# A change to a kernel

A Trainium2 kernel in Tile. Each change is traced through the code before it is run; then its result is given, and at the end why.

## The inputs

From the reference program:

~~~python
D_MODEL = 1024
BATCH = 1
SEQ = 2048
DEPTH = 1
CHUNK = 64
N_BRANCH = 4
BRANCH = D_MODEL // N_BRANCH
D_MIX = N_BRANCH * BRANCH
EPS = 1e-6
CONV_A_WIDTH = 3
CONV_A_GROUPS = 4
GLA_HEADS = 4
GLA_DK = BRANCH // 2
GLA_DV = BRANCH
GLA_GATE_RANK = 16
GLA_TAU = 16.0
POOL_WINDOWS = (2, 4, 8, 16)
POOL_GROUP = BRANCH // len(POOL_WINDOWS)
SSD_HEAD_DIM = 64
SSD_HEADS = BRANCH // SSD_HEAD_DIM
SSD_GROUPS = 2
SSD_STATE = 128
SSD_CONV = 4
SSD_XBC = BRANCH + 2 * SSD_GROUPS * SSD_STATE
PROJ_SPLITS = (BRANCH, BRANCH, BRANCH, BRANCH,
               GLA_DK, GLA_DK, GLA_DV, GLA_GATE_RANK, GLA_DV,
               BRANCH, BRANCH,
               BRANCH, SSD_XBC, SSD_HEADS)
D_PROJ = sum(PROJ_SPLITS)
kernel_name = 'hybrid_parallel_conv_gla_pool_ssd'
_first_inputs = setup_inputs
_narrow_inputs = setup_inputs
~~~

The reference program's inputs, by name, type and shape:

~~~text
x: float32 [1, 2048, 1024]
norm_w: float32 [1, 1024]
w_in: float32 [1, 1024, 3348]
conv_a_w: float32 [1, 3, 256]
gla_gate_w: float32 [1, 16, 128]
gla_gate_b: float32 [1, 128]
gla_norm_w: float32 [1, 64]
pool_w: float32 [1, 4, 64, 64]
pool_scale: float32 [1, 256]
ssd_conv_w: float32 [1, 4, 768]
ssd_conv_b: float32 [1, 768]
ssd_dt_bias: float32 [1, 4]
ssd_a_log: float32 [1, 4]
ssd_d: float32 [1, 4]
ssd_norm_w: float32 [1, 256]
w_out: float32 [1, 1024, 1024]
final_norm_w: float32 [1024]
~~~

## The kernel

This version passes the check below. Parts that the changes do not touch are left out, as marked.

~~~python
from contextlib import ExitStack
import numpy as np
import concourse.bass as bass
import concourse.tile as tile
from concourse import mybir
from concourse._compat import with_exitstack
F32 = mybir.dt.float32
F32R = mybir.dt.float32r
I32 = mybir.dt.int32
AF = mybir.ActivationFunctionType
ALU = mybir.AluOpType
PSUM = bass.MemoryType.PSUM
DRAM = bass.MemoryType.DRAM
P = 128
D = 1024
SEQ = 2048
KD = D // P
KH = KD // 2
CH = 64
SEG = 1024
NSEG = SEQ // SEG
HALF = 512
TT = SEG // P
NCS = SEG // CH
# ... lines 25 to 32 stand in the diff
OFF = dict(a_h=0, a_b=256, a_c=512, a_z=768, q=1024, k=1152, v=1280, lr=1536, g_z=1552,
           p_u=1808, p_z=2064, s_z=2320, xs=2576, B=2832, C=3088, dt=3344)
PAIRS = ('qk', 'B', 'xs', 'C', 'a_h', 'a_c', 'a_b', 'a_z', 'p_u', 'p_z')
BLOCKS = [b for n in PAIRS if n != 'p_u' for b in ((('q', 0), ('k', 0)) if n == 'qk' else ((n, 0), (n, 1)))]
NBLK = len(BLOCKS)
PC = {}
_n = 0
for _name, _w in (('caw', 6), ('psc', 2), ('scw', 24), ('scb', 6), ('gnw', 1), ('snw', 2), ('dtb', 4), ('alog', 4),
                  ('dsk', 4), ('iw', 2), ('icnt', 32), ('up', 1), ('hm', 4), ('ind', 2), ('id', P), ('msk', P)):
    PC[_name] = _n
    _n += _w
NPAR = _n
# ... lines 45 to 51 stand in the diff
    ps = ctx.enter_context(tc.tile_pool(name="ps", bufs=4))
    pkv = ctx.enter_context(tc.tile_pool(name="pkv", bufs=1))
    pg = ctx.enter_context(tc.tile_pool(name="pg", bufs=NG))
    psm = ctx.enter_context(tc.tile_pool(name="psm", bufs=2))
    dr = ctx.enter_context(tc.tile_pool(name="dr", bufs=1, space=DRAM))
    ps_acc = ctx.enter_context(tc.tile_pool(name="ps_acc", bufs=4, space=PSUM))
    ps_tr = ctx.enter_context(tc.tile_pool(name="ps_tr", bufs=2, space=PSUM))
    ps_up = ctx.enter_context(tc.tile_pool(name="ps_up", bufs=2, space=PSUM))
    uid = [0]
    def nm(s):
        uid[0] += 1
        return f"{s}_{uid[0]}"
    def acc():
        return ps_acc.tile([P, 512], F32, tag="acc", name=nm("acc"))
    def tr(n="tr"):
        return ps_tr.tile([P, 512], F32, tag="tr", name=nm(n))
    def gen(n="g"):
        return pg.tile([P, 528], F32, tag="g", name=nm(n))
    def wt(n, dtype=F32R):
        return pw.tile([P, 512], dtype, tag="w", name=nm(n))
    def ht(n):
        return ph.tile([P, KH, HALF], F32R, tag="h", name=nm(n))
    def s8(n, shape):
        return ps.tile(shape, F32, tag="s", name=nm(n))
# ... lines 76 to 78 left out
    for _ in range(NWARM):
        pe.matmul(wp_[:, 0:256], lhsT=wz_[:, 0:P], rhs=wz_[:, 0:256], start=True, stop=True)
    nwt = cp.tile([P, KD], F32, name="nwt")
# ... lines 82 to 87 left out
    def pcol(name, i=0, n=1):
        return prm[:, PC[name] + i:PC[name] + i + n]
# ... lines 90 to 100 left out
    szd = dr.tile([SEQ // P, P, 512], F32, name="szd")
    wd = dr.tile([2, P, D], F32, name="wd")
    def rsqrt(ssq, inv, n, v=None):
        y = psm.tile([P, 16], F32, tag="ny", name=nm("ny"))[:, :n]
        a = psm.tile([P, 16], F32, tag="na", name=nm("na"), bufs=1)[:, :n]
        if v is None:
            v = psm.tile([P, 16], F32, tag="nv", name=nm("nv"), bufs=1)[:, :n]
            vec.tensor_scalar(v, ssq, inv, EPS, ALU.mult, ALU.add)
        vec.tensor_single_scalar(a.bitcast(I32), v.bitcast(I32), 1, ALU.logical_shift_right)
        vec.tensor_scalar(y.bitcast(I32), a.bitcast(I32), -1, 0x5f3759df, ALU.mult, ALU.add)
        for c in (3.0, 12.0, 768.0):
            if n == 1:
                vec.scalar_tensor_tensor(a, y, v, y, ALU.mult, ALU.mult)
            else:
                vec.tensor_tensor(a, y, v, ALU.mult)
                vec.tensor_tensor(a, a, y, ALU.mult)
            vec.scalar_tensor_tensor(y, a, c, y, ALU.subtract, ALU.mult)
        return y
    def split(raw, hi, lo):
        act.copy(hi, raw)
        vec.tensor_sub(lo, raw, hi.bitcast(F32))
    def split_w(raw, n=512):
        hi, lo = wt("wh")[:, :n], wt("wl")[:, :n]
        split(raw, hi, lo)
        return hi, lo
    queue = []
    chunks = [None]
    prep_ = [None]
    side = [None]
# ... lines 130 to 136 stand in the diff
            e[0] -= 1
            if e[0] <= 0:
                queue.remove(e)
                e[1]()
    def drain(g):
        if isinstance(g, list):
            slot, g = g, g[0]
            slot[0] = None
        for _ in g or ():
            pass
    def prep7(load, w7):
# ... lines 148 to 173 stand in the diff
            ks = slice(k * P, (k + 1) * P)
            for i, (a, b) in enumerate(((wh, hl), (wh, hh), (wl, hh))):
                pe.matmul(o[:, cs], lhsT=a[:, ks], rhs=b[:, k, cs], start=start and k == 0 and i == 0,
                          stop=k == KH - 1 and i == 2, skip_group_check=True)
# ... lines 178 to 211 stand in the diff
    def copy_(dst, o):
        act.copy(dst, o)
    def ev_copy(dst):
        return lambda o: act.copy(dst, o)
    def split_h(raw, k0=0, k1=KH, pair_=None):
        hi, lo = pair_ or (ht("hh"), ht("hl"))
        split(raw[:, k0:k1, :], hi[:, k0:k1, :], lo[:, k0:k1, :])
        return hi, lo
    def split_quarter(raw):
# ... lines 221 to 241 left out
    def row_scale(hf, rt):
        ssq = psm.tile([P, 4, 2], F32, tag="ssq", name=nm("ssq"))
        for j in range(4):
            for h in range(2):
                xk = gen("xk")[:, :512]
                sp.dma_start(xk, xtok[hf * 4 + j][:, h * 512:(h + 1) * 512])
                act.activation(xk, xk, AF.Square, accum_out=ssq[:, j, h:h + 1])
        sm = psm.tile([P, 4], F32, tag="sm", name=nm("sm"))
        vec.tensor_tensor(sm, ssq[:, :, 0], ssq[:, :, 1], ALU.add)
        rstd = rsqrt(sm, 1.0 / D, 4)
        vec.tensor_single_scalar(rt, rstd, 1.0 / RS, ALU.mult)
    def along_rows(cols):
        tp = tr()
        for j in range(4):
            pe.matmul(tp[:, j * P:(j + 1) * P], lhsT=cols[:, j:j + 1].to_broadcast([P, P]), rhs=ident,
                      start=True, stop=True)
        rb = gen("rb")[:, :512]
# ... lines 259 to 278 stand in the diff
        for j in range(4):
            pe.transpose(lp[0:16, j * P:(j + 1) * P], kv[:, f * 4 + j, 256:272], ident)
        rst = pg.tile([P, 528], F32R, tag="g", name=nm("rst"))[0:96, :512]
        pool.memset(rst.bitcast(F32), 1.0)
        act.copy(rst[0:16, :], lp[0:16, :])
        vec.tensor_sub(rst[32:48, :], lp[0:16, :], rst[0:16, :].bitcast(F32))
        act.copy(rst[64:80, :], lp[0:16, :])
        return rst
    def gate_decay(rsts, aG, es):
        ts_ = []
        after = None
        for rst in rsts:
# ... lines 291 to 293 left out
            after = act.activation(t, gp, AF.Abs)
            ts_.append((t, gp))
        with tc.issue_after(after.ins):
            after = act.preload_act_table_set("natural_log_exp_and_others")
        with tc.issue_after(after.ins):
# ... lines 299 to 302 left out
            for f, (t, gp) in enumerate(ts_):
                t3 = t.rearrange("p (c t) -> p c t", c=8)
# ... lines 305 to 314 left out
    def dt_chain(kv, wt_, aD):
        def t32(n):
            return psm.tile([P, TT, 4], F32, tag=n, name=nm(n), bufs=1)
        x, e, r, m, s2 = t32("d0"), t32("d1"), t32("d2"), t32("d3"), t32("d4")
# ... lines 319 to 331 left out
        vec.scalar_tensor_tensor(x, m, -1.0, ea.unsqueeze(1).to_broadcast([P, TT, 4]), ALU.mult, ALU.mult)
        later(2, lambda: dt_decay(x, m, wt_, aD))
    def dt_decay(x, m, wt_, aD):
        xf = x.rearrange("p a b -> p (a b)")
        sx = tr()
        pe.matmul(sx[:, 0:32], lhsT=msk, rhs=xf, start=True, stop=True)
        act.activation(wt_.rearrange("p a b -> p (a b)"), sx[:, 0:32], AF.Exp)
        vec.tensor_tensor(wt_, wt_, m, ALU.mult)
        tp = tr()
        for par_ in range(2):
# ... lines 342 to 348 stand in the diff
                pe.transpose(tp[:, j * P:(j + 1) * P], t[:, j * P:(j + 1) * P], ident)
            fn(tp)
# ... lines 351 to 362 stand in the diff
                    pe.matmul(o[h * 32:(h + 1) * 32, 0:CH], lhsT=kt[r, tt, h * 32:(h + 1) * 32],
                              rhs=kv[r, tt, h * CH:(h + 1) * CH], start=True, stop=True)
            for r, o in zip(rows, up):
                for g in range(2):
                    pe.matmul(o[:, CH + g * P:CH + (g + 1) * P], lhsT=bt[r, tt, g, :],
                              rhs=wx[r, g * P:(g + 1) * P], start=True, stop=True)
            return up
        def outputs(tt, st):
            oy = tr("oy")
            tok = [slice((2 * tt + i) * CH, (2 * tt + i + 1) * CH) for i in range(2)]
# ... lines 373 to 382 left out
        def advance(tt, i, up):
            c = 2 * tt + i
            vec.scalar_tensor_tensor(sg, sg, aG[:, c:c + 1], up[:, 0:CH], ALU.mult, ALU.add)
            sb = psm.tile([P, 4, CH], F32, tag="sb", name=nm("sb"))
            pool.tensor_tensor(sb, sg.unsqueeze(1).to_broadcast([P, 4, CH]),
                               pcol('hm', 0, 4).unsqueeze(2).to_broadcast([P, 4, CH]), ALU.mult)
            so = state['sd']
            sn = psm.tile([P, 256], F32, tag="sd", name=nm("sd"), bufs=2)
            vec.tensor_tensor(sn.rearrange("p (h c) -> p h c", h=4), so.rearrange("p (h c) -> p h c", h=4),
                              aD[:, i, tt, :].unsqueeze(2).to_broadcast([P, 4, CH]), ALU.mult)
            vec.tensor_tensor(sn, sn, up[:, CH:CH + 256], ALU.add)
# ... lines 394 to 433 stand in the diff
                pe.transpose(tp[:, b * P:(b + 1) * P], kv[:, tt, b * P:(b + 1) * P], ident)
            for b in range(2):
                pe.transpose(tp[:, (2 + b) * P:(3 + b) * P], xs[:, tt, b * P:(b + 1) * P], ident)
            y = gen("y")[:, :512]
            act.activation(y[:, 0:256], tp[:, 0:256], AF.Copy, scale=pcol('gnw'))
            for b in range(2):
                act.activation(y[:, (2 + b) * P:(3 + b) * P], tp[:, (2 + b) * P:(3 + b) * P], AF.Copy,
                               scale=pcol('snw', b))
# ... lines 442 to 450 stand in the diff
    QS = ((0, 0), (0, 1), (1, 0), (1, 1))
    def ssd_conv(s, name, i0, fin):
        xin = {q: gen("xin") for q in QS}
        body = {q: xin[q][:, 3:515] for q in QS}
        def conv(j, f):
            i = i0 + j
            x = xin[j, f]
            vec.tensor_copy(x[:, 0:3], xin[j, 0][:, 512:515] if f else halo_x[:, i, :])
            if f and s + 1 < NSEG:
                vec.tensor_copy(halo_x[:, i, :], x[:, 512:515])
            t = gen("t")[:, :512]
# ... lines 462 to 468 stand in the diff
        def ev21(o):
            act.copy(body[1, 0], o)
# ... lines 471 to 485 stand in the diff
        return ev_copy(q[:, 0:HALF]), lambda o: key(0, o), q[:, HALF:SEG], kd[1], copy_, copy_, done
    hs = {}
    def a_pair(s, name):
        if name == 'a_h':
            hs.update({q: gen("ah")[:, :512] for q in QS})
            return ev_copy(hs[0, 0]), ev_copy(hs[1, 0]), hs[0, 1], hs[1, 1], copy_, copy_, lambda j: None
        if name == 'a_c':
            us = {q: gen("u") for q in QS}
            body = {q: us[q][:, 2:514] for q in QS}
            def conv(j, f, o=None):
                u, t = us[j, f], hs[j, f]
                vec.tensor_copy(u[:, 0:2], us[j, 0][:, 512:514] if f else halo_u[:, j, :])
                vec.tensor_tensor(body[j, f], body[j, f] if o is None else o, t, ALU.mult)
# ... lines 499 to 511 stand in the diff
            if name == 'a_z':
                act.activation(b[q], b[q] if o is None else o, AF.Silu)
                o = None
            vec.tensor_tensor(hs[q], b[q] if o is None else o, hs[q], ALU.mult)
            if name == 'a_z':
                spill(s, q[1], q[0], hs[q])
        def done(j):
            if j != 1:
                mul((1, 1) if j == 0 else (0, 1))
        return lambda o: mul((0, 0), o), lambda o: mul((1, 0), o), b[0, 1], b[1, 1], copy_, copy_, done
    means = {}
    def pu_pair(s):
        xs_ = {q: gen("X") for q in QS}
        body = {q: xs_[q][:, 16:528] for q in QS}
        def win(j, f):
            X = xs_[j, f]
            vec.tensor_copy(X[:, 0:16], xs_[j, 0][:, 512:528] if f else halo_p[:, j, :])
            if f and s + 1 < NSEG:
                vec.tensor_copy(halo_p[:, j, :], X[:, 512:528])
            A = means[j, f] = gen("A")
            B = gen("B")
            if j == 0:
                vec.tensor_tensor(A[:, 14:528], X[:, 14:528], X[:, 13:527], ALU.add)
                vec.scalar_tensor_tensor(B[:, 16:528], A[:, 14:526], pcol('up'), A[:, 16:528], ALU.mult, ALU.add)
            else:
                vec.tensor_tensor(A[:, 2:528], X[:, 2:528], X[:, 1:527], ALU.add)
                vec.tensor_tensor(B[:, 4:528], A[:, 4:528], A[:, 2:526], ALU.add)
                vec.tensor_tensor(A[:, 8:528], B[:, 8:528], B[:, 4:524], ALU.add)
                vec.scalar_tensor_tensor(B[:, 16:528], A[:, 8:520], pcol('up'), A[:, 16:528], ALU.mult, ALU.add)
            if s == 0 and f == 0:
                vec.tensor_tensor(A[:, 0:16], B[:, 16:32], pcol('icnt', 16 * j, 16), ALU.mult)
            vec.scalar_tensor_tensor(A[:, 16:528], B[:, 16:528], pcol('iw', j), X[:, 16:528], ALU.mult, ALU.subtract)
            if s == 0 and f == 0:
                vec.tensor_sub(A[:, 16:32], A[:, 0:16], X[:, 16:32])
        def ev11(o):
            act.copy(body[0, 0], o)
            win(0, 0)
        def ev21(o):
            act.copy(body[1, 0], o)
# ... lines 551 to 559 stand in the diff
        def mul(q, o=None):
            j, f = q
            act.activation(b[q], b[q] if o is None else o, AF.Silu)
            vec.scalar_tensor_tensor(b[q], means[q][:, 16:528], pcol('psc', j), b[q], ALU.mult, ALU.mult)
            spill(s, f, 4 + j, b[q])
        def done(j):
            if j != 1:
                mul((1, 1) if j == 0 else (0, 1))
        return lambda o: mul((0, 0), o), lambda o: mul((1, 0), o), b[0, 1], b[1, 1], copy_, copy_, done
# ... lines 569 to 583 left out
    def quarter(f, h):
        return raws.setdefault((f, h), s8("xq", [P, KH, HALF]))
    std = {}
    def prep_first(f, k0, k1, n):
        h = k0 // KH
        raw = quarter(f, h)
        if (f, h) not in std:
            std[f, h] = (ht("hh"), ht("hl"))
        for k in range(k0, k1, n):
            ks = slice(k % KH, k % KH + n)
            sp.dma_start(raw[:, ks, :], xT[f, :, k:k + n, :])
            for c in range(k, k + n):
                if c % 2 and f == 0 and c > 1:
                    act.activation(raw[:, c % KH, :], raw[:, c % KH, :], AF.Copy, scale=nwt[:, c:c + 1])
# ... lines 598 to 607 stand in the diff
        return split_w(raw)
    wk = []
    for k0, k1, n in ((0, 1, 1), (1, 2, 1), (2, 3, 1), (3, 4, 1), (4, 6, 2), (6, 8, 2)):
        prep_first(0, k0, k1, n)
        wk += [load_kv(k) for k in range(k0, k1)]
    sp.dma_start(prm, par)
    act.activation(ea, pcol('alog', 0, 4), AF.Exp)
    gst = cp.tile([96, P], F32R, name="gst")
    gw3 = gen()[0:96, 0:P]
    sp.dma_start(gw3, gw)
# ... lines 618 to 637 stand in the diff
        for k in range(0, KH, 2):
            split_h(raw, k, k + 2, dst[i])
            yield 1
    def diff(eng, o, x, y, op=ALU.subtract):
        for k in range(0, KH, 2):
            eng.tensor_tensor(o[:, k:k + 2, :], x[:, k:k + 2, :], y[:, k:k + 2, :], op)
            yield 1
# ... lines 645 to 656 stand in the diff
            for f in range(2):
                rb = along_rows(rt[:, f, :])
                for h in range(2):
                    for k in range(0, KH, 2):
                        r = quarter(f, h)[:, k:k + 2, :]
                        vec.tensor_tensor(r, r, rb.unsqueeze(1).to_broadcast([P, 2, HALF]), ALU.mult)
                        yield 1
            for n, r in (('b11', b11), ('b21', b21), ('b22', b22)):
                yield from split_gen(H, n, r)
# ... lines 666 to 668 left out
        yield from diff(pool, b12, b12, b22)
        yield from diff(vec, b22, b22, b11, ALU.add)
        yield from split_gen(H, 't2', b22)
        yield from diff(pool, b21, b21, b22)
        for n, r in (('t1', b11), ('t3', b12), ('t4', b21)):
            yield from split_gen(H, n, r)
    def wout_gen(H):
        b11, b12, b21, b22 = [quarter(c, h) for h in range(2) for c in range(2)]
        yield from split_gen(H, 'b11', b11)
# ... lines 678 to 691 stand in the diff
        aD = psm.tile([P, 2, TT, 4], F32, tag="aD", name=nm("aD"), bufs=1)
        wt_ = psm.tile([P, TT, 4], F32, tag="wt", name=nm("wt"), bufs=1)
        es, rsts = [], []
        H = {}
        for f in range(2):
            if f and s == 0:
                for k in range(0, KD, 2):
# ... lines 699 to 710 left out
            if f == 0:
                if s:
                    drain(half_gen(1))
            later(3, lambda f=f: rsts.append(gate(f, kv)))
        later(6, lambda: gate_decay(rsts, aG, es))
        later(7, lambda: dt_chain(kv, wt_, aD))
        wzt = [load_z(k) for k in range(KD)]
        side[0] = rows_gen(s, H)
        def spill_z(i, o):
            z = gen("z")[:, :512]
            act.copy(z, o)
            sp.dma_start(szd[s * TT + i], z)
        for tt in range(4):
# ... lines 724 to 731 stand in the diff
            spill_z(4 + i, o[i])
        drain(side)
# ... lines 734 to 747 stand in the diff
            transposed(t, lambda tp: act.copy(xs[:, f * 4:f * 4 + 4, j * P:(j + 1) * P],
                                              tp.rearrange("p (a b) -> p a b", a=4)))
        def fin_C(j, f, t):
            act.activation(cc[:, j, f * HALF:(f + 1) * HALF], t, AF.Silu)
        def after_chunks(tt):
            if tt % 4 == 3:
                later(1, lambda: gate_outputs(s, tt // 4, kv, xs, rt))
        def consumers(name):
            if name == 'qk':
                return qk_pair(q, kt, es)
            if name in ('B', 'xs', 'C'):
                i0, fin = dict(B=(2, fin_B), xs=(0, fin_xs), C=(4, fin_C))[name]
                return ssd_conv(s, name, i0, fin)
            if name == 'p_u':
                return pu_pair(s)
            if name == 'p_z':
                return pz_pair(s)
# ... lines 765 to 798 stand in the diff
        sp.dma_start(fw[c], fnw[:, c * 512:(c + 1) * 512].to_broadcast([P, 512]))
        vec.tensor_single_scalar(fw[c], fw[c], 1.0 / RS, ALU.mult)
    def square(r, x, sq, i, cs=slice(0, 512)):
        act.activation(x[:, cs], r, AF.Square, accum_out=sq[:, i:i + 1])
        if i == 0:
            vec.tensor_scalar(sq[:, 3:4], sq[:, 0:1], 1.0 / D, EPS, ALU.mult, ALU.add)
        else:
            vec.scalar_tensor_tensor(sq[:, 3:4], sq[:, i:i + 1], 1.0 / D, sq[:, 3:4], ALU.mult, ALU.add)
    def emit(tt, r, sq):
        rs = rsqrt(None, None, 1, v=sq[:, 3:4])
        for c in range(2):
            cs = slice(c * 512, (c + 1) * 512)
            vec.scalar_tensor_tensor(r[:, cs], r[:, cs], rs, fw[c], ALU.mult, ALU.mult)
            sp.dma_start(out[tt, :, cs], r[:, cs])
    def load_x(tt):
        xk = []
        for c in range(2):
            x = gen("xk")[:, :512]
            sp.dma_start(x, xtok[tt][:, c * 512:(c + 1) * 512])
            xk.append(x)
        return xk
# ... lines 820 to 856 stand in the diff
    c = np.ascontiguousarray
    x0 = np.asarray(x)[0]
    a = {}
    a['xtok'] = c(x0.reshape(SEQ // P, P, D))
    a['xT'] = c(x0.reshape(SEQ // HALF, HALF, KD, P).transpose(0, 3, 2, 1))
    w = np.asarray(w_in)[0]
    wk = np.concatenate([w[:, OFF['v']:OFF['lr'] + 16], w[:, OFF['dt']:OFF['dt'] + 4]], axis=1)
    a['wkv'] = c(wk.reshape(KD, P, KVN).transpose(1, 0, 2).reshape(P, KD * KVN))
    a['wpu'] = c(w[:, OFF['p_u']:OFF['p_u'] + 256].T.reshape(2, P, D))
# ... lines 866 to 886 left out
    for g, win in enumerate(WINS):
# ... lines 888 to 913 left out
def kernel(**inputs):
# ... lines 915 to 918 left out
    args = {k: nc.dram_tensor(f"in_{k}", v.shape, mybir.dt.from_np(v.dtype), kind="ExternalInput").ap()
# ... lines 920 to 925 left out
~~~

## The check

Each version is built for the chip and then run in the instruction-level simulator with its race detector on. The run must end, and the outputs must be finite and agree with the reference within bounds. A version can fail by a data race, a semaphore race, a deadlock, NaN or inf, wrong values, a read of memory that it has not written, or a refusal by the build. The simulator fills memory that was never written with NaN and refuses most reads of bytes that still belong to an earlier tile. Tile gives a tile its slot at its first write; tiles of one tag take their slots in the order in which the code first writes them, while other ready work may be reordered; a deadlock over slots is found when the kernel is built.

## Change 1, to the kernel above

~~~diff
--- before.py
+++ after.py
@@ -25,8 +25,8 @@
 EPS = 1e-6
 RS = -8192.0
 NWARM = 4
-NW = 20
-NG = 10
+NW = 18
+NG = 12
 TPT = 3
 WINS = (2, 4, 8, 16)
 KVN = 276
@@ -45,7 +45,25 @@
 @with_exitstack
 def tile_hybrid_trunk(ctx: ExitStack, tc: tile.TileContext, xtok, xT, wkv, wch, wpu, wz, wo, pw_, nw, par, gw, fnw, out):
     nc = tc.nc
-    vec, act, pe, sp, pool = nc.vector, nc.scalar, nc.tensor, nc.sync, nc.gpsimd
+    strict = [False]
+    class Ordered:
+        def __init__(self, eng):
+            self.eng, self.last = eng, None
+        def __getattr__(self, name):
+            def call(*args, **kw):
+                f = getattr(self.eng, name)
+                if not strict[0]:
+                    self.last = None
+                    return f(*args, **kw)
+                if self.last is None:
+                    r = f(*args, **kw)
+                else:
+                    with tc.issue_after(self.last):
+                        r = f(*args, **kw)
+                self.last = r.ins
+                return r
+            return call
+    vec, act, pe, sp, pool = [Ordered(e) for e in (nc.vector, nc.scalar, nc.tensor, nc.sync, nc.gpsimd)]
     cp = ctx.enter_context(tc.tile_pool(name="cp", bufs=1))
     ph = ctx.enter_context(tc.tile_pool(name="ph", bufs=14))
     pw = ctx.enter_context(tc.tile_pool(name="pw", bufs=NW))
@@ -130,7 +148,7 @@
     def later(n, fn):
         queue.append([n, fn])
     def tick():
-        for g in (chunks, prep_, side):
+        for g in (chunks, prep_, side, side):
             if g[0] is not None and next(g[0], 0) == 0:
                 g[0] = None
         for e in list(queue):
@@ -148,26 +166,19 @@
         a11, a12, a21, a22 = [wt("wr", F32) for _ in range(4)]
         load(a11, a12, a21, a22)
         yield 1
-        w7.append(split_w(a11))
+        w7['a11'] = split_w(a11)
         s1 = wt("ws", F32)
         pool.tensor_add(s1, a21, a22)
         s2 = wt("ws", F32)
         pool.tensor_add(s2, s1, a11)
-        yield 1
-        w7.append(split_w(s2))
         pool.tensor_add(a21, a21, a11)
         yield 1
-        w7.append(split_w(a12))
-        yield 1
-        w7.append(split_w(a21))
+        w7['a12'] = split_w(a12)
         pool.tensor_add(a12, a12, s2)
         yield 1
-        w7.append(split_w(s1))
-        yield 1
-        w7.append(split_w(a22))
-        yield 1
-        w7.append(split_w(a12))
-        yield 1
+        for n, r in (('s2', s2), ('s1', s1), ('s3', a21), ('a22', a22), ('s4', a12)):
+            w7[n] = split_w(r)
+            yield 1
     def mm12(o, w, h, start, cs=slice(0, 512)):
         (wh, wl), (hh, hl) = w, h
         for k in range(KH):
@@ -178,34 +189,34 @@
     ahead = [None]
     def first7(w7, H):
         a = acc()
-        mm12(a, w7[0], H['b11'], True)
+        mm12(a, w7['a11'], H['b11'], True)
         ahead[0] = a
-        tick()
     def pair7(w7, H, ev11, ev21, d12, d22, cp2, cp3, done, after=None):
         a = ahead[0]
         b = acc()
         act.activation(b, a, AF.Copy, scale=-1.0)
-        mm12(b, w7[1], H['t2'], False)
+        mm12(b, w7['s2'], H['t2'], False)
         cp2(d12, b)
         tick()
-        mm12(a, w7[2], H['b21'], False)
+        mm12(a, w7['a12'], H['b21'], False)
         ev11(a)
         tick()
-        mm12(b, w7[3], H['t3'], False)
+        e = acc()
+        mm12(e, w7['s1'], H['t1'], True)
+        tick()
+        mm12(b, w7['s3'], H['t3'], False)
         cp3(d22, b)
-        tick()
-        e = acc()
-        mm12(e, w7[4], H['t1'], True)
         vec.tensor_sub(d22, d22, e)
         done(0)
         tick()
-        mm12(b, w7[5], H['t4'], False)
+        if after is not None:
+            after()
+            tick()
+        mm12(b, w7['a22'], H['t4'], False)
         ev21(b)
         done(1)
         tick()
-        if after is not None:
-            after()
-        mm12(e, w7[6], H['b22'], False)
+        mm12(e, w7['s4'], H['b22'], False)
         vec.tensor_sub(d12, e, d12)
         done(2)
         tick()
@@ -259,20 +270,19 @@
         act.copy(rb, tp)
         return rb
     def fold_pu(j):
-        wt_ = [wt("wr", F32) for _ in range(2)]
-        for h in range(2):
-            sp.dma_start(wt_[h], wpu[j][:, h * 512:(h + 1) * 512])
         mix = gen("mix")[:, :P]
         sp.dma_start(mix, pw_[j])
         def fold(h):
+            wu = gen("wu")[:, :512]
+            sp.dma_start(wu, wpu[j][:, h * 512:(h + 1) * 512])
             tp = tr()
             for i in range(4):
-                pe.matmul(tp[:, i * P:(i + 1) * P], lhsT=wt_[h][:, i * P:(i + 1) * P], rhs=mix, start=True, stop=True)
+                pe.matmul(tp[:, i * P:(i + 1) * P], lhsT=wu[:, i * P:(i + 1) * P], rhs=mix, start=True, stop=True)
             raw = gen("fw")[:, :512]
             act.copy(raw, tp)
             sp.dma_start(wd[j][:, h * 512:(h + 1) * 512], raw)
         later(2, lambda: fold(0))
-        later(4, lambda: fold(1))
+        later(3, lambda: fold(1))
     last_exp = [None]
     def gate(f, kv):
         lp = tr()
@@ -342,7 +352,7 @@
             pe.matmul(tp[:, par_ * 32:par_ * 32 + 32], lhsT=pcol('ind', par_).to_broadcast([P, P]), rhs=xf,
                       start=True, stop=True)
         last_exp[0] = act.activation(aD.rearrange("p a b c -> p (a b c)"), tp[:, 0:64], AF.Exp)
-    def transposed(t, fn, lag=4):
+    def transposed(t, fn, lag=2):
         def go():
             tp = tr()
             for j in range(4):
@@ -351,12 +361,13 @@
         later(lag, go)
     def chunk_loop(kv, kt, q, aG, aD, bt, xs, wt_, cc, after):
         rows = (slice(0, CH), slice(CH, P))
-        def update(tt):
-            wx = psm.tile([P, 4, CH], F32, tag="wx", name=nm("wx"), bufs=2)
+        def inputs(tt):
+            wx = psm.tile([P, 4, CH], F32, tag="wx", name=nm("wx"), bufs=1)
             x4 = xs[:, tt, :].rearrange("p (h c) -> p h c", h=4)
             pool.tensor_tensor(wx, x4, wt_[:, tt, :].unsqueeze(2).to_broadcast([P, 4, CH]), ALU.mult)
             pool.tensor_tensor(x4, x4, pcol('dsk', 0, 4).unsqueeze(2).to_broadcast([P, 4, CH]), ALU.mult)
-            wx = wx.rearrange("p h c -> p (h c)")
+            return wx.rearrange("p h c -> p (h c)")
+        def update(tt, wx):
             up = [ps_up.tile([P, 512], F32, tag="up", name=nm("up")) for _ in range(2)]
             for r, o in zip(rows, up):
                 for h in range(4):
@@ -394,40 +405,50 @@
             state['sd'] = sn
             return sb.rearrange("p a b -> p (a b)"), sn
         st = None
+        wx = inputs(0)
+        yield 1
         for tt in range(TT):
             if tt:
                 outputs(tt - 1, st)
-            ups = update(tt)
+            yield 1
+            ups = update(tt, wx)
+            if tt + 1 < TT:
+                wx = inputs(tt + 1)
             st = [advance(tt, i, ups[i]) for i in range(2)]
-            for _ in range(TPT):
-                yield 1
+            yield 1
+        yield 1
         outputs(TT - 1, st)
     def gate_outputs(s, f, kv, xs, rt):
         ts4 = range(f * 4, f * 4 + 4)
         so = psm.tile([P, 4, 4], F32, tag="so", name=nm("so"), bufs=1)
         sy = psm.tile([P, 4], F32, tag="sy", name=nm("sy"))
-        szs = []
-        for i, tt in enumerate(ts4):
+        ro = []
+        szs = {}
+        def squares(i, tt):
             sq = gen("sq")[:, :256]
             act.activation(sq, kv[:, tt, 0:256], AF.Square)
             vec.tensor_reduce(so[:, i, :], sq.rearrange("p (h c) -> p h c", h=4), mybir.AxisListType.X, ALU.add)
-        ro = rsqrt(so.rearrange("p a b -> p (a b)"), 1.0 / CH, 16)
-        vec.tensor_single_scalar(ro, ro, 1.0 / RS, ALU.mult)
+        def scales_():
+            ro.append(rsqrt(so.rearrange("p a b -> p (a b)"), 1.0 / CH, 16))
+            vec.tensor_single_scalar(ro[0], ro[0], 1.0 / RS, ALU.mult)
+        def fetch(i, tt):
+            szs[i] = gen("sz")[:, :512]
+            sp.dma_start(szs[i], szd[s * TT + tt])
         def gated(i, tt):
-            sz = gen("sz")[:, :512]
-            sp.dma_start(sz, szd[s * TT + tt])
+            sz = szs[i]
             act.activation(sz, sz, AF.Silu, scale=1.0 if s else rt[:, f, i:i + 1])
             oc = kv[:, tt, 0:256]
             o4 = oc.rearrange("p (h c) -> p h c", h=4)
-            vec.tensor_tensor(o4, o4, ro[:, 4 * i:4 * i + 4].unsqueeze(2).to_broadcast([P, 4, CH]), ALU.mult)
+            vec.tensor_tensor(o4, o4, ro[0][:, 4 * i:4 * i + 4].unsqueeze(2).to_broadcast([P, 4, CH]), ALU.mult)
             vec.tensor_tensor(oc, oc, sz[:, 0:256], ALU.mult)
             vec.tensor_tensor(xs[:, tt, :], xs[:, tt, :], sz[:, 256:512], ALU.mult)
-            act.activation(sz[:, 256:512], xs[:, tt, :], AF.Square, accum_out=sy[:, i:i + 1])
+        def sums(i, tt):
+            act.activation(szs[i][:, 256:512], xs[:, tt, :], AF.Square, accum_out=sy[:, i:i + 1])
         def finish():
             ry = rsqrt(sy, 1.0 / 256, 4)
             for i, tt in enumerate(ts4):
                 vec.tensor_scalar(xs[:, tt, :], xs[:, tt, :], ry[:, i:i + 1], 1.0 / RS, ALU.mult, ALU.mult)
-                later(1 + i, lambda tt=tt: to_mix(tt))
+                later(3 + i, lambda tt=tt: to_mix(tt))
         def to_mix(tt):
             tp = tr()
             for b in range(2):
@@ -442,9 +463,13 @@
             y3 = y.rearrange("p (b n) -> p b n", b=4)
             sp.dma_start(yd[s * TT + tt, :, 2:4, :], y3[:, 0:2, :])
             sp.dma_start(yd[s * TT + tt, :, 6:8, :], y3[:, 2:4, :])
+        later(3, scales_)
         for i, tt in enumerate(ts4):
-            later(1 + i, lambda i=i, tt=tt: gated(i, tt))
-        later(6, finish)
+            later(1 + i // 2, lambda i=i, tt=tt: squares(i, tt))
+            later(2 + i, lambda i=i, tt=tt: fetch(i, tt))
+            later(4 + i, lambda i=i, tt=tt: gated(i, tt))
+            later(5 + i, lambda i=i, tt=tt: sums(i, tt))
+        later(9, finish)
     def spill(s, f, blk, y):
         t0 = s * TT + f * 4
         sp.dma_start(yd[t0:t0 + 4, :, blk, :].rearrange("t p n -> p t n"), y.rearrange("p (t n) -> p t n", t=4))
@@ -462,7 +487,7 @@
             act.activation(t, x[:, 3:515], AF.Identity, bias=pcol('scb', i), scale=pcol('scw', 4 * i + 3))
             for k in (2, 1, 0):
                 vec.scalar_tensor_tensor(t, x[:, k:k + 512], pcol('scw', 4 * i + k), t, ALU.mult, ALU.add)
-            fin(j, f, t)
+            later(1, lambda: fin(j, f, t))
         def ev11(o):
             act.copy(body[0, 0], o)
             conv(0, 0)
@@ -471,15 +496,15 @@
             conv(1, 0)
         def done(j):
             if j == 1:
-                conv(1, 1)
+                later(2, lambda: conv(1, 1))
             elif j == 2:
-                conv(0, 1)
+                later(2, lambda: conv(0, 1))
         return ev11, ev21, body[0, 1], body[1, 1], copy_, copy_, done
     def qk_pair(q, kt, es):
         kd = [gen("kd")[:, :512] for _ in range(2)]
         def key(f, o):
             vec.tensor_tensor(kd[f], o, es[f], ALU.mult)
-            transposed(kd[f], lambda tp: act.copy(kt[:, f * 4:f * 4 + 4, :], tp.rearrange("p (a b) -> p a b", a=4)))
+            transposed(kd[f], lambda tp: act.copy(kt[:, f * 4:f * 4 + 4, :], tp.rearrange("p (a b) -> p a b", a=4)), 2)
         def done(j):
             if j == 0:
                 key(1, kd[1])
@@ -499,13 +524,15 @@
                 if f and s + 1 < NSEG:
                     vec.tensor_copy(halo_u[:, j, :], u[:, 512:514])
                 act.activation(t, u[:, 2:514], AF.Copy, scale=pcol('caw', 3 * j + 2))
-                for k in (1, 0):
-                    vec.scalar_tensor_tensor(t, u[:, k:k + 512], pcol('caw', 3 * j + k), t, ALU.mult, ALU.add)
+                def taps():
+                    for k in (1, 0):
+                        vec.scalar_tensor_tensor(t, u[:, k:k + 512], pcol('caw', 3 * j + k), t, ALU.mult, ALU.add)
+                later(1, taps)
             def done(j):
                 if j == 1:
-                    conv(1, 1)
+                    later(1, lambda: conv(1, 1))
                 elif j == 2:
-                    conv(0, 1)
+                    later(1, lambda: conv(0, 1))
             return (lambda o: conv(0, 0, o), lambda o: conv(1, 0, o), body[0, 1], body[1, 1], copy_, copy_, done)
         b = {q: gen("b")[:, :512] for q in QS if q[1] or name == 'a_z'}
         def mul(q, o=None):
@@ -551,9 +578,9 @@
             win(1, 0)
         def done(j):
             if j == 1:
-                win(1, 1)
+                later(2, lambda: win(1, 1))
             elif j == 2:
-                win(0, 1)
+                later(2, lambda: win(0, 1))
         return ev11, ev21, body[0, 1], body[1, 1], copy_, copy_, done
     def pz_pair(s):
         b = {q: gen("pz")[:, :512] for q in QS}
@@ -598,10 +625,12 @@
                 else:
                     vec.tensor_scalar_mul(raw[:, c % KH, :], raw[:, c % KH, :], nwt[:, c:c + 1])
             split_h(raw, k % KH, k % KH + n, std[f, h])
-    def load_kv(k):
+    def fetch_kv(k):
         raw = wt("wr", F32)[:, :KVN]
         sp.dma_start(raw, wkv[:, k * KVN:(k + 1) * KVN])
-        return split_w(raw, KVN)
+        return raw
+    def load_kv(k):
+        return split_w(fetch_kv(k), KVN)
     def load_z(k):
         raw = wt("wr", F32)
         sp.dma_start(raw, wz[k])
@@ -618,20 +647,30 @@
     vec.tensor_copy(gst, gw3)
     vec.tensor_sub(gst[64:96, :], gw3[64:96, :], gst[64:96, :].bitcast(F32))
     scales = {}
+    def ahead_of(n, loads, uses):
+        for i in range(len(uses) + n):
+            if i < len(loads):
+                loads[i]()
+            if i >= n:
+                uses[i - n]()
+                yield 1
     def next_rows(s):
-        for f in range(2):
-            rb = along_rows(scales[2 * s + f])
-            for h in range(2):
-                raw = quarter(f, h)
-                for k in range(0, KH, 2):
-                    sp.dma_start(raw[:, k:k + 2, :], xT[2 * s + f, :, h * KH + k:h * KH + k + 2, :])
-                    for c in (k, k + 1):
-                        vec.scalar_tensor_tensor(raw[:, c, :], raw[:, c, :], nwt[:, h * KH + c:h * KH + c + 1], rb,
-                                                 ALU.mult, ALU.mult)
-                    yield 1
+        rb = {}
+        def load(f, h, k):
+            if h == 0 and k == 0:
+                rb[f] = along_rows(scales[2 * s + f])
+            sp.dma_start(quarter(f, h)[:, k:k + 2, :], xT[2 * s + f, :, h * KH + k:h * KH + k + 2, :])
+        def use(f, h, k):
+            raw = quarter(f, h)
+            for c in (k, k + 1):
+                vec.scalar_tensor_tensor(raw[:, c, :], raw[:, c, :], nwt[:, h * KH + c:h * KH + c + 1], rb[f],
+                                         ALU.mult, ALU.mult)
+        parts = [(f, h, k) for f in range(2) for h in range(2) for k in (0, 2)]
+        return ahead_of(2, [lambda q=q: load(*q) for q in parts], [lambda q=q: use(*q) for q in parts])
     def next_wout():
         for c, h in ((0, 0), (1, 0), (1, 1), (0, 1)):
             sp.dma_start(quarter(c, h), wo[c, h])
+            yield 1
             yield 1
     def split_gen(dst, i, raw):
         dst[i] = (ht("hh"), ht("hl"))
@@ -645,12 +684,15 @@
     def chain(*gs):
         for g in gs:
             yield from g
+    def pause(n):
+        for _ in range(n):
+            yield 1
     def half_gen(f):
         return chain(*[split_gen(std, (f, h), quarter(f, h)) for h in range(2)])
     def kv_gen(wk):
-        for k in range(KD):
-            wk.append(load_kv(k))
-            yield 1
+        raws_ = []
+        return ahead_of(3, [lambda k=k: raws_.append(fetch_kv(k)) for k in range(KD)],
+                        [lambda k=k: wk.append(split_w(raws_[k], KVN)) for k in range(KD)])
     def rows_gen(s, H):
         b11, b12, b21, b22 = [quarter(f, h) for h in range(2) for f in range(2)]
         if s == 0:
@@ -678,14 +720,14 @@
         yield from diff(vec, b11, b11, b12)
         t2 = pkv.tile([P, KH, HALF], F32, tag="kv", name=nm("t2"))
         yield from diff(vec, t2, b22, b11, ALU.add)
-        yield from diff(pool, b12, b12, b22)
+        drain(diff(pool, b12, b12, b22))
         yield from split_gen(H, 't2', t2)
         yield from split_gen(H, 'b21', b21)
-        yield from diff(pool, b21, b21, t2)
-        for n, r in (('t3', b12), ('t1', b11), ('t4', b21), ('b22', b22)):
+        drain(diff(pool, b21, b21, t2))
+        for n, r in (('t1', b11), ('t3', b12), ('t4', b21), ('b22', b22)):
             yield from split_gen(H, n, r)
     wk_next = []
-    w7_next = []
+    Hw = {}
     for s in range(NSEG):
         kv = pkv.tile([P, TT, KVN], F32, tag="kv", name=nm("kv"))
         aG = psm.tile([P, NCS], F32, tag="aG", name=nm("aG"), bufs=1)
@@ -724,8 +766,14 @@
             o = acc()
             block_tok([std[0, 0], std[0, 1]], tt, wzt, o)
             spill_z(tt, o)
-        w7 = []
+        w7 = {}
         prep_[0] = prep7(load_pair(PAIRS[0]), w7)
+        if s + 1 < NSEG:
+            fold_pu(0)
+            later(3, lambda: fold_pu(1))
+            for f in range(2):
+                scales[2 * s + 2 + f] = psm.tile([P, 4], F32, tag="rt2", name=nm("rt2"))
+                later(2 + 3 * f, lambda f=f: row_scale(2 * s + 2 + f, scales[2 * s + 2 + f]))
         o = [acc() for _ in range(4)]
         outer4([std[1, 0], std[1, 1]], wzt, 512, o)
         for i in range(4):
@@ -734,14 +782,14 @@
         drain(prep_)
         std.clear()
         raws.clear()
+        strict[0] = True
         kq = s8("kq", [P, 2, SEG])
         kt, q = kq[:, 0, :].rearrange("p (t c) -> p t c", t=TT), kq[:, 1, :]
         bt = s8("bt", [P, TT, 2, P])
+        cc = s8("cc", [P, 2, SEG])
         xs = s8("xs", [P, TT, 256])
-        cc = s8("cc", [P, 2, SEG])
         def fin_B(j, f, t):
-            with tc.issue_after(last_exp[0].ins):
-                act.activation(t, t, AF.Silu)
+            act.activation(t, t, AF.Silu)
             transposed(t, lambda tp: act.copy(bt[:, f * 4:f * 4 + 4, j, :], tp.rearrange("p (a b) -> p a b", a=4)))
         def fin_xs(j, f, t):
             act.activation(t, t, AF.Silu)
@@ -765,34 +813,29 @@
             return a_pair(s, name)
         first7(w7, H)
         for n, name in enumerate(PAIRS):
-            w_next, wk, Hw = [], [], {}
+            w_next, wk = {}, []
             if n + 1 < len(PAIRS):
                 prep_[0] = prep7(load_pair(PAIRS[n + 1]), w_next)
             elif s + 1 < NSEG:
                 prep_[0] = kv_gen(wk)
             else:
                 prep_[0] = prep7(load_rows(0), w_next)
-            if name == 'a_h':
-                chunks[0] = chunk_loop(kv, kt, q, aG, aD, bt, xs, wt_, cc, after_chunks)
+            if w_next is not None and not (n + 1 == len(PAIRS) and s + 1 < NSEG):
+                next(prep_[0])
+            if name == 'C':
+                later(3, lambda: chunks.__setitem__(0, chunk_loop(kv, kt, q, aG, aD, bt, xs, wt_, cc, after_chunks)))
+            if name == 'a_z':
                 if s + 1 < NSEG:
-                    later(1, lambda: fold_pu(0))
-                    later(6, lambda: fold_pu(1))
-            if name == 'a_c' and s + 1 < NSEG:
-                for f in range(2):
-                    scales[2 * s + 2 + f] = psm.tile([P, 4], F32, tag="rt2", name=nm("rt2"))
-                    later(1 + 4 * f, lambda f=f: row_scale(2 * s + 2 + f, scales[2 * s + 2 + f]))
-            if name == 'p_u':
-                side[0] = next_rows(s + 1) if s + 1 < NSEG else next_wout()
-            if name == 'p_z':
-                drain(side)
-                side[0] = half_gen(0) if s + 1 < NSEG else wout_gen(Hw)
+                    later(6, lambda: side.__setitem__(0, chain(next_rows(s + 1), pause(8), half_gen(0))))
+                else:
+                    later(6, lambda: side.__setitem__(0, chain(next_wout(), pause(2), wout_gen(Hw))))
             def after():
-                drain(prep_)
-                if w_next:
-                    first7(w_next, H if n + 1 < len(PAIRS) else Hw)
-            pair7(w7, H, *consumers(name), after=after)
+                first7(w_next, H if n + 1 < len(PAIRS) else Hw)
+            pair7(w7, H, *consumers(name), after=after if n + 1 < len(PAIRS) or s + 1 == NSEG else None)
+            drain(prep_)
             w7 = w_next
         drain(side)
+        strict[0] = s + 1 == NSEG
     NTT = SEQ // P
     fw = [gen("fw")[:, :512] for _ in range(2)]
     for c in range(2):
@@ -820,37 +863,52 @@
     def sqt():
         return psm.tile([P, 4], F32, tag="sq", name=nm("sq"), bufs=4)
     H = Hw
+    class Rows:
+        def __init__(self, tt):
+            self.tt = tt
+            self.x = [load_x(tt + i) for i in range(2)]
+            self.sq = [sqt() for _ in range(2)]
+        def take(self):
+            r2 = s8("r2", [P, 2, D])
+            self.rows = [r2[:, i, :] for i in range(2)]
+            self.r = [[r2[:, i, c * 512:(c + 1) * 512] for c in range(2)] for i in range(2)]
+        def ev11(self, o):
+            vec.tensor_tensor(self.r[0][0], o, self.x[0][0], ALU.add)
+            square(self.r[0][0], self.x[0][0], self.sq[0], 0)
+        def ev21(self, o):
+            vec.tensor_tensor(self.r[1][0], o, self.x[1][0], ALU.add)
+            square(self.r[1][0], self.x[1][0], self.sq[1], 1)
+        def cp2(self, d, o):
+            vec.scalar_tensor_tensor(d, o, 1.0, self.x[0][1], ALU.mult, ALU.subtract)
+        def cp3(self, d, o):
+            vec.tensor_tensor(d, o, self.x[1][1], ALU.add)
+        def done(self, j):
+            if j == 0:
+                square(self.r[1][1], self.x[1][1], self.sq[1], 0)
+            elif j == 1:
+                later(2, lambda: emit(self.tt + 1, self.rows[1], self.sq[1]))
+            else:
+                square(self.r[0][1], self.x[0][1], self.sq[0], 1)
+                if self.tt + 2 < NTT:
+                    later(3, lambda: emit(self.tt, self.rows[0], self.sq[0]))
+                else:
+                    emit(self.tt, self.rows[0], self.sq[0])
+    rows = Rows(0)
     for tt in range(0, NTT, 2):
-        w_next = []
+        w_next = {}
+        nxt = []
         if tt + 2 < NTT:
             prep_[0] = prep7(load_rows(tt + 2), w_next)
-        r2 = s8("r2", [P, 2, D])
-        xa, xb = load_x(tt), load_x(tt + 1)
-        sa, sb_ = sqt(), sqt()
-        r = [[r2[:, i, c * 512:(c + 1) * 512] for c in range(2)] for i in range(2)]
-        def ev11(o):
-            vec.tensor_tensor(r[0][0], o, xa[0], ALU.add)
-            square(r[0][0], xa[0], sa, 0)
-        def ev21(o):
-            vec.tensor_tensor(r[1][0], o, xb[0], ALU.add)
-            square(r[1][0], xb[0], sb_, 1)
-            emit(tt + 1, r2[:, 1, :], sb_)
-        def cp2(d, o):
-            vec.scalar_tensor_tensor(d, o, 1.0, xa[1], ALU.mult, ALU.subtract)
-        def cp3(d, o):
-            vec.tensor_tensor(d, o, xb[1], ALU.add)
-        def done(j):
-            if j == 0:
-                square(r[1][1], xb[1], sb_, 0)
-            elif j == 2:
-                square(r[0][1], xa[1], sa, 1)
-                emit(tt, r2[:, 0, :], sa)
-        def after():
-            drain(prep_)
-            if w_next:
-                first7(w_next, H)
-        pair7(w7, H, ev11, ev21, r[0][1], r[1][1], cp2, cp3, done, after=after)
+            next(prep_[0])
+            later(3, lambda: nxt.append(Rows(tt + 2)))
+        rows.take()
+        pair7(w7, H, rows.ev11, rows.ev21, rows.r[0][1], rows.r[1][1], rows.cp2, rows.cp3, rows.done,
+              after=(lambda: first7(w_next, H)) if tt + 2 < NTT else None)
+        drain(prep_)
         w7 = w_next
+        rows = nxt[0] if nxt else None
+    while queue:
+        tick()
 def _pack(x, norm_w, w_in, conv_a_w, gla_gate_w, gla_gate_b, gla_norm_w, pool_w, pool_scale, ssd_conv_w, ssd_conv_b,
           ssd_dt_bias, ssd_a_log, ssd_d, ssd_norm_w, w_out, final_norm_w):
     f = np.float32
~~~

### Trace

1. Diff in order.
- NW 20→18 (tag "w"), NG 10→12 (tag "g").
- `Ordered` wraps the five engines. With `strict[0]` set, each instruction is issued after the previous one on that engine.
- `tick` steps `side` twice.
- prep7 stores by name, splits a12 before s2.
- pair7 computes e earlier and puts `after` before the a22 product.
- fold_pu loads through "g".
- chunk_loop splits off `inputs`; wx goes to bufs=1.
- gate_outputs is spread over ticks.
- conv, win and taps are deferred by `later`.
- kv_gen and next_rows load ahead. wout_gen is reordered, and Hw is one dict.
- The chunk loop starts in C, and side starts in a_z.
- The output loop becomes `Rows`.

2. Space. "w" loses 2·2048 = 4096 B and "g" gains 2·2112 = 4224 B, so +128 B. wx loses one 1024 B buffer. The net is down, so no refusal comes from there.

3. Can 18 "w" slots hang a strict queue? A pair starts with 14 tiles less the a11 pair consumed by first7, so 12; `next(prep_[0])` adds 4 raws: 16. Tick 1 follows the s2 product: 10 old + 4 raws + 2 halves − 1 + s1 + s2 = 17. Tick 2: 8 old + 7 + 2 = 17. Tick 3: 6 old + 9 + 2 = 17, then 16. Tick 4: 4 old + 10 + 2 = 16, then 15. Tick 5 comes after first7 frees 2: 13 + 2 = 15. Ticks 6 and 7 peak at 14 and 13. It ends at 12 as it began. kv_gen at p_z: tick 1 has 10 + 4 raws + 2 = 16, and the drain peaks at 14 + 1 + 2 = 17. Before the pairs, 16 wzt tiles and 4 raws exceed 18, but `strict` is off there and outer4 reads wzt without needing the raws. 18 suffices.

4. Is every named weight there before use? After one `next`, tick 1 makes a11; `after` runs before tick 5, so `first7(w_next, ...)` finds it. s4 appears at tick 7, and `drain(prep_)` closes any rest before `w7 = w_next`. The last s=0 pair has no `after`, and next segment calls first7 itself.

5. pair7 values. b = −a + s2·t2 is copied to d12; b += s3·t3 goes to d22, less e = s1·t1; b += a22·t4 is ev21; e += s4·b22, and d12 = e − d12. Only order moved. PSUM: b, e and the next a are three of 4 acc tiles, each its own bank, so e's `start` clears no other group. The PSUM page's written-bits matter for b, seeded by ScalarE. The four z accumulators (512-column spills) use all four banks just before, and later matmuls write 512 columns, so the bits are set.

6. Does the chunk loop read ahead of its producers? `later(3, ...)` sets it in the queue phase of C tick 3, so inputs(0) runs at C4, update(0) at C6, outputs(0) at C7. xs for f=0, j=1: conv before xs tick 6, fin at 6, transpose at C1. The last xs piece (0,1): conv C1, fin C2, transpose C4, written before inputs(4). cc j=1, f=0: fin at C6, before outputs(0) at C7. cc for f=1 is finished at a_h2; outputs(4) is at a_c1. A middle trip, outputs(3), is at a_h6; the last, outputs(7), at a_b1. Single wx: inputs(tt+1) is written after update(tt)'s matmuls and waits only on them.

7. gate_outputs from T: squares +1, +1, +2, +2; scales_ +3; fetch +2..+5; gated +4..+7; sums +5..+8; finish +9; to_mix +12..+15. `ro[0]` and `szs[i]` exist before gated. ro uses one of two "ny" buffers; f=0 starts at a_h6, and its last gated is a_c6. f=1 starts at a_b1, its scales_ at a_b4, so no third live "ny". Its last to_mix falls at p_u2.

8. "g" live counts under strict order. a_c4: hs 4, us 3, sz 3: 10. Before a_c6: hs 4, us 4, sz 2: 10. a_b6: hs 4, b 1, sz 3, y 1: 9. p_u6: X 4, A 2, B 1: 7. Output loop tick 3: fw 2, xk 3 + 4 new: 9. outputs' inner lines are left out; the printed totals leave two slots.

9. Tag "s", four slots: kq, bt, cc, xs. The first three end by a_b1, xs at p_u2. For s=0, side starts stepping at a_z7: quarters 1 and 2 at a_z7, 3 at p_u1, 4 at p_u2. That DMA is issued before the queue phase that holds to_mix(tt=7). Does SP wait for something behind it? It waits on PE transposes of xs, whose inputs were ready at a_z3 and whose tr slot needs only earlier copies. Nothing on PE there needs quarter 4; its use is at p_u3. A stall, no cycle. For s=1 the quarters come at a_z7, p_u1, p_u2, p_u3, after xs is read.

10. Tag "h", 14 slots, s=1. p_u5: Hw b11 follows first7's last read of H b11. p_u7: t2 takes the kv buffer, free since p_u2. p_z1: t2, p_z2: b21, p_z3: t1, p_z4: t3, each after its old namesake's product. p_z5: the split of t4 comes before `mm12(b, w7['a22'], H['t4'], False)`, with 10 new and 4 old tiles live: full. Is that a hang on ScalarE? The blocked act.copy waits for that PE product, which needs only w7 a22 (split in p_u) and b, whose copy by cp3 came earlier on ScalarE; first7's a11 was split at tick 1. PE proceeds and releases the pair. p_z6 and b22 repeat this: e's reader, `vec.tensor_sub(d22, d22, e)`, is earlier. No cycle. s=0: pause ends at p_u7, std needs b11 and t2 slots at p_z1 and p_z2, both free.

11. Deferred work. a_c taps of (0,1) run at a_b1, before mul (0,1) at done(2). win(0,1) runs at p_z1, before its mul. `later` lambdas bind per-call j, f, t.

12. Output loop. Rows(tt+2) loads at tick 3; the former emit(tt) runs at tick 2, so four "sq" buffers serve. The last iteration emits row tt directly, tt+1 by `later(2)` at tick 6, and `while queue` closes the rest. Square with i=0 precedes i=1 for both rows.

13. Forecast. No step leaves a fault. The riskiest spots are the strict-order slot waits; the tightest is the t4 split at p_z5, closed by the PE line `mm12(b, w7['a22'], H['t4'], False)`, which needs nothing behind the blocked copy. Hidden lines (outputs, outer4) leave some risk of a slot deadlock. A pass is expected.

Verdict before the run: it passes the check (chance of passing: 75 in 100).

### Result

The version passed the check. It also gave the right result on a Trainium2 chip.

## Why change 1 passed

A near version deadlocked:

~~~text
DeadlockException: Deadlock detected!
Tile xq_618_3151 (needed by I-3152, InstDMACopy from kernel.py::62) is waiting for a slot of tag 's' of pool 'ps' (bufs=4); all of that tag's slots are held by xq_594_3029, xq_596_3033, xq_608_3092, xs_235_1158.
If the tiles on a line above must be live at the same time, raise bufs= for their tag or give some of them another tag.
  line 980, in kernel: with tile.TileContext(nc) as tc:
~~~

From that version to this one (the hunks that bear on the fault; 4 others are left out):

~~~diff
--- before.py
+++ after.py
@@ -149,5 +149,5 @@
         queue.append([n, fn])
     def tick():
-        for g in (chunks, prep_, side, side if not strict[0] else [None]):
+        for g in (chunks, prep_, side, side):
             if g[0] is not None and next(g[0], 0) == 0:
                 g[0] = None
@@ -409,5 +409,4 @@
         yield 1
         for tt in range(TT):
-            yield 1
             if tt:
                 outputs(tt - 1, st)
@@ -468,8 +467,8 @@
         for i, tt in enumerate(ts4):
             later(1 + i // 2, lambda i=i, tt=tt: squares(i, tt))
-            later(2 + 2 * i, lambda i=i, tt=tt: fetch(i, tt))
-            later(4 + 2 * i, lambda i=i, tt=tt: gated(i, tt))
-            later(5 + 2 * i, lambda i=i, tt=tt: sums(i, tt))
-        later(12, finish)
+            later(2 + i, lambda i=i, tt=tt: fetch(i, tt))
+            later(4 + i, lambda i=i, tt=tt: gated(i, tt))
+            later(5 + i, lambda i=i, tt=tt: sums(i, tt))
+        later(9, finish)
     def spill(s, f, blk, y):
         t0 = s * TT + f * 4
@@ -822,12 +825,9 @@
             if name == 'C':
                 later(3, lambda: chunks.__setitem__(0, chunk_loop(kv, kt, q, aG, aD, bt, xs, wt_, cc, after_chunks)))
-            if name == 'p_u':
+            if name == 'a_z':
                 if s + 1 < NSEG:
-                    later(2, lambda: side.__setitem__(0, next_rows(s + 1)))
+                    later(6, lambda: side.__setitem__(0, chain(next_rows(s + 1), pause(8), half_gen(0))))
                 else:
-                    later(2, lambda: side.__setitem__(0, next_wout()))
-            if name == 'p_z':
-                drain(side)
-                side[0] = half_gen(0) if s + 1 < NSEG else wout_gen(Hw)
+                    later(6, lambda: side.__setitem__(0, chain(next_wout(), pause(2), wout_gen(Hw))))
             def after():
                 first7(w_next, H if n + 1 < len(PAIRS) else Hw)
~~~

Tightest place: tag "s", four slots. `next_rows` needs four quarters while `xs` holds one until the last `to_mix`. With `strict[0]` set, nothing on an engine passes a blocked instruction.

Near version, first segment, from the printed lines. The extra `yield 1` puts outputs(7) at a_z2, `later(12, finish)` runs at p_u7 and the four to_mix at p_z3 to p_z6. `side`, set at p_u2 and stepped once a tick under strict, loads its fourth quarter at p_u7. The message agrees: xq_618 waits while xq_594, xq_596, xq_608 and xs_235 hold the slots. `drain(side)` then writes that quarter's VectorE uses before p_z's `vec.tensor_sub(d22, d22, e)`. The message does not name the rest of the cycle. Likely: VectorE waits for the DMA, the DMA for the last to_mix, and that transpose is ordered on PE behind `mm12(e, w7['s4'], H['b22'], False)`, which waits for VectorE to read e.

Passing version: outputs(7) at a_b1, `later(9, finish)`, last to_mix at p_u2. The fourth DMA is in the same tick and its first use at p_u3, so no PE work depending on that use precedes the transpose. The rule comes from code and message. The near version yields no program for a chip.

The trace in hindsight. Step 9 decided it: quarter 4 and to_mix(7) both at p_u2, use at p_u3; the recount agrees.

Step 3 is false in "10 old + 4 raws + 2 halves − 1 + s1 + s2 = 17". a11 is still read by `pool.tensor_add(a21, a21, a11)` after s2's first write, so the peak is 18, exactly NW. It fits with no slot spare, and falls to 17 afterwards.

Steps 4, 6, 7, 10 and 12 recount correctly. Step 8 rested partly on the left-out `outputs` lines. The pass settles that doubt and the slot-deadlock doubt of step 13 for this version.

To carry over. When engines are forced into written order, place each tile that needs a full tag's slot against the last use of the holder, and check that neither that use nor any instruction before it on its engine waits, directly or through other engines, on the new tile's blocked first write or on anything behind that write on its engine. Count a tag's peak at each first write, before the releases that follow it.
